# A change to a kernel

A Trainium2 kernel in raw Bass. Each change is traced through the code before it is run; then its result is given, and at the end why.

## The inputs

From the reference program:

~~~python
D_MODEL = 1024
BATCH = 1
SEQ = 1024
DEPTH = 1
GLA_HEADS = 4
GLA_DV = D_MODEL // GLA_HEADS
GLA_DK = GLA_DV // 2
GLA_RANK = 16
GLA_TAU = 16.0
GLA_CHUNK = 64
SWA_HD = 64
SWA_HEADS = D_MODEL // SWA_HD
SWA_KV_HEADS = 2
SWA_WINDOW = 128
ROPE_DIM = SWA_HD // 4
ROPE_THETA = 500000.0
D_FF = 2816
CONV_W = 3
N_BRANCH = 2
LN_EPS = 1e-5
RMS_EPS = 1e-6
ALPHA = (2.0 * DEPTH) ** 0.25
BETA = (8.0 * DEPTH) ** -0.25
N_MOD = 6
SPLITS = (
    GLA_HEADS * GLA_DK,
    GLA_HEADS * GLA_DK,
    GLA_HEADS * GLA_DV,
    GLA_HEADS * GLA_DV,
    GLA_RANK,
    SWA_HEADS * SWA_HD,
    SWA_KV_HEADS * SWA_HD,
    SWA_KV_HEADS * SWA_HD,
    N_BRANCH * D_MODEL,
)
D_IN = sum(SPLITS)
SPLIT_POINTS = tuple(int(v) for v in np.cumsum(SPLITS)[:-1])
_first_inputs = first_inputs
_narrow_inputs = first_inputs
DEPTH_2 = 2
GRID_W = 64
CTX_LEN = 256
N_EVEN = (DEPTH_2 + 1) // 2
N_ODD = DEPTH_2 // 2
NORM_EPS = 1e-6
ROPE_BASE = 10000.0
RET_HEADS = 8
RET_HD = 64
RWKV_HEADS = 8
def setup_inputs(seed=0):
    out = dict(first_inputs(seed))
    for name, value in second_inputs(seed + 1).items():
        if name != "x":
            out[name + "_2"] = value
    return out
def setup_inputs(seed=0):
    import zlib
    import numpy as np
    out = dict(_drawn_inputs(seed))
    spreads = {}
    factors = {}
    for name, (base, spread) in spreads.items():
        noise = np.random.default_rng([zlib.crc32(name.encode()), seed]).standard_normal(out[name].shape)
        drawn = base * np.exp(spread * noise) if base else spread * noise
        out[name] = __import__('jax').numpy.asarray(drawn.astype(out[name].dtype))
    for name, factor in factors.items():
        out[name] = (out[name] * factor).astype(out[name].dtype)
    return out
~~~

## The kernel

This version passes the check below. Parts that the changes do not touch are left out, as marked.

~~~python
import math
from collections import namedtuple
from contextlib import ExitStack, contextmanager
import numpy as np
import concourse.bass as bass
from concourse import mybir
F32 = mybir.dt.float32
I32 = mybir.dt.int32
U32 = mybir.dt.uint32
F32R = mybir.dt.float32r
ALU = mybir.AluOpType
ACT = mybir.ActivationFunctionType
AX_X = mybir.AxisListType.X
P = 128
D = 1024
KC = D // P
SEQ = 1024
# ... lines 18 to 20 left out
ALL = CTX + SEQ
# ... lines 22 to 25 left out
DMA = 16
@contextmanager
def stage(nc, name, *signals):
    sems = {s: nc.alloc_semaphore(f"{name}_{s}") for s in signals}
    with ExitStack() as mem:
        def sb(label, shape, dt=F32):
            return mem.enter_context(nc.sbuf_tensor(f"{name}_{label}", shape, dt))
        def ps(label, shape=(P, 512), dt=F32):
            return mem.enter_context(nc.psum_tensor(f"{name}_{label}", list(shape), dt))
        with nc.Block() as block:
            yield block, namedtuple("Signals", signals)(**sems), sb, ps
    nc.clear_and_free_semaphores(list(sems.values()))
    nc.all_engine_barrier()
# ... lines 39 to 49 left out
def gemm_units(s, sb, ps, hi, lo, w, strips, plan):
# ... lines 51 to 64 left out
    def load(eng, c):
# ... lines 66 to 124 left out
GH, GDK, GDV, CH = 4, 128, 256, 64
# ... lines 126 to 128 left out
def project_stage(nc, name, ident, parts, w, tiles, kinds, hi=None, lo=None, gates=None, alpha=1.0, affine=None, norm="rms", final=None):
# ... lines 130 to 135 left out
    with stage(nc, name, "const", "cols", "w0", "w1", "w2", "w3", "w_hi", "w_lo", "x_even", "x_odd", "silu", "gated", "turned", "y_hi", "y_lo", "mm", "r_out", "res_even", "res_odd", "var", "std", "normed", "root", "xn", "back", "h", "h_hi", "h_lo", "kept_even", "kept_odd") as (block, s, sb, ps):
# ... lines 137 to 174 left out
        def _(sp):
# ... lines 176 to 194 left out
            load_x(0)
            for k in range(KC):
# ... lines 197 to 203 stand in the diff
            load_res(1)
            in_order(step)
        @block.gpsimd
        def _(pool):
# ... lines 208 to 215 left out
            for m, k in enumerate(kinds):
                pool.dma_start(gate_rows[:, m], k.gate.partition_broadcast(P)).then_inc(s.const, DMA)
                for c, v in enumerate((k.scale, k.shift, k.weight)):
                    if v is not None:
                        pool.dma_start(cols[:, m, c, :], col_view(v), allow_slow_non_contiguous=True).then_inc(s.const, DMA)
            if affine:
                pool.dma_start(g_row[:], affine[0].partition_broadcast(P)).then_inc(s.const, DMA)
                pool.dma_start(b_row[:], affine[1].partition_broadcast(P)).then_inc(s.const, DMA)
            if final is not None:
                pool.dma_start(f_row[:], final.partition_broadcast(P)).then_inc(s.const, DMA)
# ... lines 226 to 230 left out
        def _(pe):
            def step(what, t):
                if what == "turn":
                    if gates:
                        pe.wait_ge(s.gated, t + 1)
# ... lines 236 to 266 left out
        def _(act):
# ... lines 268 to 274 left out
            def step(what, t):
# ... lines 276 to 297 left out
                if what == "h" and hi is not None:
# ... lines 299 to 304 left out
                    for k in range(KC):
                        act.activation(h[:, k, :], pb[k // 4][:, (k % 4) * P:(k % 4 + 1) * P], ACT.Identity,
                                       scale=cols[:, m, 0, k:k + 1], bias=cols[:, m, 1, k:k + 1])
# ... lines 308 to 315 left out
        def _(dve):
            def gated(t):
# ... lines 318 to 345 left out
            def step(what, t):
# ... lines 347 to 379 left out
                if what == "last":
                    dve.wait_ge(s.std, (t + 1) * n_norms)
# ... lines 382 to 399 left out
            gated(0)
            gated(1)
# ... lines 402 to 409 left out
def gla_stage(nc, ident, P1, w_lr, b_lr, norm_g, t_prefix, t_suffix, t_causal, YB, Y1):
    PERIOD = (("mask", 0), ("state_a", 0), ("gsum", 1), ("turn_q", 1), ("turn_k", 1), ("dmid", 1), ("exp", 1), ("attend", 0), ("kv_b", 0),
              ("mid", 1), ("gates", 0), ("silu", 1), ("ops", 1), ("kmid", 1), ("scores", 1), ("state_b", 0), ("square", 0), ("var", 0),
              ("kv_a", 1), ("y", 0), ("out", 0), ("load", 3))
    def in_order(part):
        for t in range(-1, NT):
            for what, later in PERIOD:
                if 0 <= t + later < NT:
# ... lines 418 to 424 stand in the diff
        yb = sb("yb", [P, 2, D])
        lr = sb("lr", [P, NT, 16])
# ... lines 427 to 445 left out
        S = sb("S", [P, 3, GH, GDV])
        sq = sb("sq", [P, GDV])
# ... lines 448 to 456 left out
        def _(sp):
            def part(what, t):
                if what != "load":
                    return
                if t >= 3:
                    sp.wait_ge(s.kv, 2 * (t - 3) + 2)
                    sp.wait_ge(s.gated, t - 2)
                sp.dma_start(x_all[:, t % 3], P1[t * P:(t + 1) * P, 0:C_LR]).then_inc((s.x0, s.x1, s.x2)[t % 3], DMA)
# ... lines 465 to 469 left out
            part("load", 0)
            sp.dma_start(causal[:], t_causal).then_inc(s.const, DMA)
            for h in range(GH):
                sp.dma_start(g_row[:, h, :], norm_g.partition_broadcast(P)).then_inc(s.const, DMA)
            part("load", 1)
            in_order(part)
        @block.gpsimd
        def _(pool):
            def load(t):
                par, tile = t % 2, slice(t * P, (t + 1) * P)
                if t >= 2:
                    pool.wait_ge(s.e_gate, t - 1)
                pool.dma_start(ga[:, par], P1[tile, C_GA:C_GB]).then_inc((s.ga_even, s.ga_odd)[par], DMA)
                pool.dma_start(gb[:, par], P1[tile, C_GB:C_GB + D]).then_inc((s.gb_even, s.gb_odd)[par], DMA)
                pool.dma_start(yb[:, par], YB[tile, :]).then_inc((s.gb_even, s.gb_odd)[par], DMA)
# ... lines 485 to 498 stand in the diff
            load(1)
            in_order(part)
            pool.wait_ge(s.stored_even, NT // 2 * DMA)
            pool.wait_ge(s.stored_odd, NT // 2 * DMA)
        @block.tensor
        def _(pe):
            def part(what, t):
# ... lines 506 to 540 left out
                if what in ("kv_a", "kv_b"):
                    half = slice(0, CH) if what == "kv_a" else slice(CH, P)
# ... lines 543 to 574 left out
            def part(what, t):
                par = t % 2
                if what == "exp":
                    act.wait_ge(s.gcum, t + 1)
                    if t >= 2:
                        act.wait_ge(s.state, 2 * t - 2)
                    act.activation(e_cum[:, par], bank[1][:], ACT.Exp).then_inc(s.cum_out, 1)
                    act.wait_ge(s.gsuf, t + 1)
                    if t:
                        act.wait_ge(s.ops, t)
                    act.activation(e_suf[:], bank[0][:], ACT.Exp).then_inc(s.e_cum, 1)
                if what == "mid":
                    act.wait_ge(s.dmid, t + 1)
                    if t:
                        act.wait_ge(s.kmid, t)
                    act.activation(e_up[:], dmid[:], ACT.Exp)
                    act.activation(e_dn[:], dmid[:], ACT.Exp, scale=-1.0).then_inc(s.e_mid, 1)
                if what == "silu":
                    x_in(act, t)
                    if t >= 2:
                        act.wait_ge(s.y, t - 1)
                    act.activation(eg[:, par, 0], x_all[:, t % 3, C_R:C_R + D], ACT.Silu)
                    act.wait_ge((s.ga_even, s.ga_odd)[par], (t // 2 + 1) * DMA)
                    act.activation(eg[:, par, 1], ga[:, par], ACT.Sigmoid).then_inc(s.e_gate, 1)
                    act.wait_ge((s.gb_even, s.gb_odd)[par], (t // 2 + 1) * (2 * DMA))
                    act.activation(gb[:, par], gb[:, par], ACT.Sigmoid).then_inc(s.b_gate, 1)
                if what == "square":
                    act.wait_ge(s.o_done, t + 1)
                    if t:
                        act.wait_ge(s.y, t)
                    for h in range(GH):
                        act.activation(sq[:], head(6, h), ACT.Square, accum_out=ss[:, h:h + 1])
                        act.drain()
                    act.sem_inc(s.sq, 1)
                    act.wait_ge(s.var, t + 1)
                    act.activation(rs[:], ss[:], ACT.Sqrt).then_inc(s.std, 1)
# ... lines 611 to 627 left out
        def _(dve):
            scale = float(GDK) ** -0.5
            def part(what, t):
# ... lines 631 to 637 left out
                if what == "ops":
# ... lines 639 to 649 left out
                    dve.scalar_tensor_tensor(qmid[:], bank[2][:], scale, e_up[:], ALU.mult, ALU.mult)
# ... lines 651 to 669 left out
                if what == "gates":
                    dve.wait_ge(s.e_gate, t + 1)
# ... lines 672 to 677 stand in the diff
                if what == "y":
                    dve.wait_ge(s.std, t + 1)
                    dve.reciprocal(rs[:], rs[:])
                    dve.drain()
                    if t >= 2:
                        dve.wait_ge((s.stored_even, s.stored_odd)[par], t // 2 * DMA)
# ... lines 684 to 689 stand in the diff
            dve.sem_inc(s.init, 1)
            dve.memset(S[:, 0], 0.0)
# ... lines 692 to 700 left out
ROPE_F = 8
# ... lines 702 to 739 left out
def in_stage(nc, ident, t_eye, padded, src, w_first, b_first, w_in, P1, pos, sinks, t_mask, t_first, t_freq, YB, conds, mods):
    with stage(nc, "g_in", "id_in", "zero", "pad_out", "c_in", "c_silu", "f0", "f1", "f2", "f3", "f4", "f5", "f6", "f7", "bias_T", "row_mm", "rows", "cond", "silu", "rows_in", "cols_T", "cols", "in_even", "in_odd", "var", "std", "xn", "in_T", "h", "h_hi", "h_lo",
# ... lines 742 to 761 left out
        rope = sb("rope", [P, 4, 18, ROPE_F])
# ... lines 763 to 1300 left out
def down_stage(nc, ident, fT, w, x_in, ctx, X2, gate, affine, kinds, hi, lo):
    blocks = len(PASSES) * FC
    after = blocks + 2
# ... lines 1304 to 1329 left out
        for what, lag in lags:
# ... lines 1331 to 1333 left out
    with stage(nc, "down", "const", "cols", "raw_even", "raw_odd", "f_hi", "w_hi", "f_lo", "w_lo", "mm", "evac", "x_even", "x_odd", "var", "std",
# ... lines 1335 to 1363 left out
        def _(sp):
            def load(b):
# ... lines 1366 to 1429 left out
        def _(act):
# ... lines 1431 to 1440 left out
            def piece(what, n):
# ... lines 1442 to 1446 left out
                if what == "back":
# ... lines 1448 to 1452 left out
                    for k in range(KC):
                        act.activation(h[:, k, :], pt[k // 4][:, (k % 4) * P:(k % 4 + 1) * P], ACT.Identity,
                                       scale=cols[:, m, 0, k:k + 1], bias=cols[:, m, 1, k:k + 1])
# ... lines 1456 to 1540 left out
U_RQ, U_RV, U_RZ, U_WZ, U_SHIFT, SHIFT_W, EVEN_IN = 0, 1024, 1536, 2048, 2560, 1792, 4352
HN, HD = 8, 64
# ... lines 1543 to 1610 left out
def retention_tables():
# ... lines 1612 to 1615 left out
    rope = np.zeros((ALL, 2, 32), np.float32)
    rope[:CTX, 0] = 1.0
    rope[CTX:, 0], rope[CTX:, 1] = np.cos(ang), np.sin(ang)
    sk, tq = np.arange(P)[:, None], np.arange(P)[None, :]
    dist = np.stack([np.maximum(tq - sk, 0), tq >= sk, np.maximum(sk - tq, 0), sk >= tq], 1).astype(np.float32)
# ... lines 1621 to 1623 left out
    return rope.reshape(ALL, 64), dist, q_pos, k_pos
def retention_stage(nc, ident, U2, decay, t_rope, t_dist, t_qpos, t_kpos, YB2):
    FIRST = (("rotate", 1), ("turn", 1), ("copy", 1), ("kd", 1), ("kv", 1), ("score", 1), ("keep", 1), ("silu", 1), ("am", 0), ("forward", 0), ("load", 5))
    SECOND = (("backward", 2), ("place", 2), ("qd", 2), ("out", 1), ("square", 0), ("var", 0), ("root", 0), ("y", 0), ("store", 0))
    def in_order(part):
        for t in range(-1, NTA):
# ... lines 1630 to 1635 left out
            if t == 4:
                part("q_exp", 0)
        for n in range(-2, NTA):
# ... lines 1639 to 1645 stand in the diff
        v = sb("v", [P, NTA, 512])
        z = sb("z", [P, NTA, 512])
        am = sb("am", [P, NTA, 2, 4, P])
# ... lines 1649 to 1655 left out
        dist = sb("dist", [P, 4, P])
        qpos = sb("qpos", [P, 2, P])
        kpos = sb("kpos", [P, 2])
        lg_all = sb("lg_all", [P, 2, HN])
        lg_half = sb("lg_half", [P, 2, 4])
        kdec = sb("kdec", [P, 2, HN, 1])
        gch = sb("gch", [P, 2, 4, 1])
# ... lines 1663 to 1668 left out
        sq = sb("sq", [P, HN, HD])
# ... lines 1670 to 1677 left out
        qk_in = (s.qk0, s.qk1, s.qk2, s.qk3)
        v_in = (s.v0, s.v1, s.v2, s.v3, s.v4)
        @block.sync
        def _(sp):
            def part(what, t):
                if what == "load":
                    if t >= 4:
                        sp.wait_ge(s.turned, t - 3)
                        sp.wait_ge(s.k_dec, t - 3)
                    sp.dma_start(qk[:, t % 4], U2[t * P:(t + 1) * P, 0:1024]).then_inc(qk_in[t % 4], DMA)
                if what == "store":
# ... lines 1689 to 1704 stand in the diff
            in_order(part)
            sp.wait_ge(s.stored_even, NTA // 2 * DMA)
            sp.wait_ge(s.stored_odd, NTA // 2 * DMA)
        @block.gpsimd
        def _(pool):
            def follow(to, of, d):
                pool.tensor_tensor(carry[:], kv[:, of, d], gch[:, d].broadcast_to([P, 4, HD]), ALU.mult)
                pool.drain()
# ... lines 1713 to 1718 stand in the diff
                if what == "backward" and 0 < t < NTA - 1:
                    follow(BWD_ORDER[t], BWD_ORDER[t - 1], 1)
                if what == "place":
                    u, par = BWD_ORDER[t], t % 2
                    if t >= 2:
                        pool.wait_ge(s.y_done, t - 1)
                    for a in range(2):
                        e = slice(a * HD, (a + 1) * HD)
                        if u:
                            pool.tensor_copy(st[e, par, 0, :, e], kv[e, u - 1, 0])
                        if t:
                            pool.tensor_copy(st[e, par, 1, :, e], kv[e, BWD_ORDER[t - 1], 1])
# ... lines 1731 to 1737 stand in the diff
            in_order(part)
        @block.tensor
        def _(pe):
            def part(what, t):
                if what == "turn":
# ... lines 1743 to 1745 left out
                    if t:
                        pe.wait_ge(s.qk, t)
                    for half, dst in ((0, pq), (512, pk)):
                        for b in range(4):
                            op = pe.transpose(dst[:, b, :], qk[:, t % 4, half + b * P:half + (b + 1) * P], ident[:])
# ... lines 1751 to 1760 left out
                if what == "score":
                    pe.wait_ge(s.qk, t + 1)
                    if t:
                        pe.wait_ge(s.am, t)
                    for h in range(HN):
                        half = slice(h % 2 * HD, (h % 2 + 1) * HD)
                        op = pe.matmul(pa[h % 2][:, h // 2, :], kT[half, t % 2, h // 2, :], qT[half, t, h // 2, :], start=True, stop=True)
                    op.then_inc(s.scores, 1)
                if what == "out":
# ... lines 1770 to 1782 left out
                    op.then_inc(s.y_done, 1)
            in_order(part)
        @block.scalar
        def _(act):
            def part(what, t):
                if what == "copy":
                    act.wait_ge(s.turned, t + 1)
                    if t >= 2:
                        act.wait_ge(s.scores, t - 1)
                    act.activation(qT[:, t], pq[:], ACT.Copy)
                    act.activation(kT[:, t % 2], pk[:], ACT.Copy).then_inc(s.qk, 1)
                if what == "keep":
                    act.wait_ge(s.kv, t + 1)
                    for d in range(2):
                        for a in range(2):
                            e = slice(a * HD, (a + 1) * HD)
                            op = act.activation(kv[e, t, d], pkv[d][e, :, e], ACT.Copy)
# ... lines 1800 to 1805 stand in the diff
                    act.drain()
                    act.sem_inc(s.dmat, 1)
                if what == "q_exp":
                    for d in range(2):
                        for b in range(4):
                            act.activation(qdec[:, d, b, :], qpos[:, d, :], ACT.Exp, scale=lg_half[:, d, b:b + 1])
                    act.drain()
                    act.sem_inc(s.q_exp, 1)
                if what == "silu" and t == NTA - 1:
                    act.wait_ge(s.z_in, DMA)
                    for n in range(NTA // 2):
                        op = act.activation(z[:, 2 * n:2 * n + 2], z[:, 2 * n:2 * n + 2], ACT.Silu)
                    op.then_inc(s.silu, 1)
                if what == "square":
                    act.wait_ge(s.y_done, t + 1)
                    if t:
                        act.wait_ge(s.y, t)
                    for h in range(HN):
                        act.activation(sq[:, h], po[t % 3][:, h // 2, h % 2 * HD:(h % 2 + 1) * HD], ACT.Square, accum_out=ss[:, h:h + 1])
                    act.drain()
                    act.sem_inc(s.sq, 1)
# ... lines 1827 to 1835 stand in the diff
            in_order(part)
        @block.vector
        def _(dve):
            def part(what, t):
                if what == "rotate":
                    dve.wait_ge(qk_in[t % 4], (t // 4 + 1) * DMA)
                    if t == NTC:
                        dve.wait_ge(s.rope, DMA)
                    heads = qk[:, t % 4].rearrange("p (h d) -> p h d", d=HD)
# ... lines 1845 to 1861 left out
                if what == "dist_mask":
                    dve.wait_ge(s.dmat, 1)
# ... lines 1864 to 1913 left out
def rwkv_prep_stage(nc, ident, U2, U2q, w0, w2, a0, a2, kk_w, ka, rk_w, PC, PD, t_feats, t_decay, w1, b1, f1, w2h, b2, f2, w3, t_fwd, KS):
# ... lines 1915 to 1953 left out
        for what, n in order():
# ... lines 1955 to 1965 left out
    with stage(nc, "prep", "const", "rows_in", "x_even", "x_odd", "near_even", "near_odd", "mixed", "keyed", "root", "tanh", "turned", "tT",
# ... lines 1967 to 1975 left out
        sq = sb("sq", [P, HN, HD])
# ... lines 1977 to 1991 left out
        dec = ws[:, 5 * SEQ:6 * SEQ].rearrange("p (b c) -> p b c", b=2)
# ... lines 1993 to 2037 left out
            def part(what, t):
                if what == "front":
                    sp.dma_start(feats[0:33], t_feats).then_inc(s.f_const, DMA)
                    sp.dma_start(w1s[:], w1).then_inc(s.f_const, DMA)
                    load_near(0)
                    load_x(0)
                    load_dec(0)
                    load_dec(1)
                    load_near(1)
                    load_x(1)
                if what == "mix":
                    store_rv(t)
                    if t + 2 < NTA:
                        load_near(t + 2)
                if what == "scale" and t + 2 < NT:
                    load_dec(t + 2)
                if what == "scale" and t == NT - 1:
                    load_w(0)
                    load_w(1)
                if what == "dots" and t + 2 < NTA:
                    load_x(t + 2)
                if what == "spec_out" and t % 4 == 3 and t // 4 + 2 < FCH:
                    load_w(t // 4 + 2)
# ... lines 2061 to 2067 left out
            def part(what, t):
                par = t % 2
                if what == "dots":
                    pool.wait_ge(s.scaled_out, t + 1)
                    pool.wait_ge(s.k_done, t + 1)
                    tile, done = slice(t * P, (t + 1) * P), (s.stored_even, s.stored_odd)[par]
                    pool.dma_start(PC[tile, 1024:1536], okk[:, par]).then_inc(done, DMA)
                    pool.dma_start(PC[tile, 1536:], dots[:, par]).then_inc(done, DMA)
                    pool.dma_start(PD[:, tile, :].rearrange("d p n -> p d n"), od[:, par].rearrange("p d a n -> p d (a n)")).then_inc(done, DMA)
                if what == "spec_out":
                    pool.wait_ge(s.s_out, t + 1)
                    fr, o, n = t // 4, t // 2 % 2, t % 2
                    pool.dma_start(KS[o, fr * P:(fr + 1) * P, n * 2 * HYW:(n + 1) * 2 * HYW], so[:, par].rearrange("p a c -> p (a c)")).then_inc((s.ks_even, s.ks_odd)[par], DMA)
# ... lines 2081 to 2085 left out
        def _(pe):
            def part(what, t):
# ... lines 2088 to 2123 left out
                if what == "lora":
# ... lines 2125 to 2127 left out
                    for n, d in ((0, 0), (0, 1), (1, 0), (1, 1)):
                        half = slice(d * 64, (d + 1) * 64)
# ... lines 2130 to 2143 left out
            def part(what, t):
                par = t % 2
                if what == "sine":
                    act.wait_ge(s.arg, t + 1)
                    act.activation(hid, arg, ACT.Sin).then_inc(s.sine, 1)
                if what == "low":
                    act.wait_ge(s.mixed, t + 1)
                    if t:
                        act.wait_ge(s.turned, t)
                    act.activation(td[:, 0, :], x[:, par, 1536:1664], ACT.Tanh)
                    act.activation(td[:, 1, :], x[:, par, 1664:1792], ACT.Copy)
                    act.drain()
                    act.sem_inc(s.tanh, 1)
                    if t:
                        act.wait_ge(s.ring, 4 * t)
                    act.wait_ge(s.turned, t + 1)
                    act.activation(tT[:], pt, ACT.Copy).then_inc(s.tT, 1)
                if what == "norm":
                    act.wait_ge(s.keyed, t + 1)
                    for h in range(HN):
                        act.activation(sq[:, h], kk[:, h], ACT.Square, accum_out=ss[:, h])
                    act.drain()
                    act.activation(ss[:], ss[:], ACT.Sqrt).then_inc(s.root, 1)
                if what == "lora_out":
                    act.wait_ge(s.lora_b, t + 1)
                    act.activation(sg[:], sg[:], ACT.Sigmoid).then_inc(s.sig, 1)
                    act.drain()
                    if t >= 2:
                        act.wait_ge((s.stored_even, s.stored_odd)[par], t // 2 * (3 * DMA))
                    act.activation(od[:, par, :, 0], sg[:, 0], ACT.Copy, scale=-math.exp(-0.5)).then_inc(s.scaled_out, 1)
                if what == "spec_out":
                    act.wait_ge(s.s_mm, t + 1)
                    if t >= 2:
                        act.wait_ge(s.s_out, t - 1)
                    act.activation(odd[:, par], acc[:, 2 * par + 1], ACT.Copy).then_inc(s.odd_out, 1)
# ... lines 2179 to 2292 left out
        before = (j < t) if d == 0 else (j > t)
# ... lines 2294 to 2306 left out
def rwkv_stage(nc, ident, PC, PD, t_sums, t_ends, t_pairs, t_level, t_eye16, AD, TD, RW, U2, ln_w, ln_b, YB2):
# ... lines 2308 to 2311 left out
    halves = [slice(0, HD), slice(HD, P)]
# ... lines 2313 to 2315 left out
    for u in DONE[2:NTA - 2]:
        GATED.append(max(GATED[-1] + 1, last_unit[u] + 2))
# ... lines 2318 to 2326 stand in the diff
    LATER = ("y_end", "y_load_z", "y_center", "y_square", "y_bonus")
    sums_at = PERIOD.index(("T1_out", 0))
    ENDING = tuple(p for p in PERIOD[:sums_at] if p[0] not in LATER) + PERIOD[sums_at:sums_at + 1]
# ... lines 2330 to 2336 stand in the diff
        if count > 0:
            eng.wait_ge(sem, count)
# ... lines 2339 to 2348 left out
        for what, n in FINAL:
# ... lines 2350 to 2357 left out
    def half(image, g):
        return image.rearrange("(h g x) -> g h x", g=2, x=HALF_IMAGE)[g, :, 0:HD * HD].rearrange("h (p t) -> p h t", p=HD)
# ... lines 2360 to 2366 stand in the diff
        xd = sb("xd", [P, 2, 3, 512])
        sums = sb("sums", [P, 2, P])
# ... lines 2369 to 2389 left out
        X = sb("X", [P, HN, HD])
# ... lines 2391 to 2396 left out
        yx = sb("yx", [P, 2, 512])
        yo = sb("yo", [P, 512])
        yv = sb("yv", [P, HN, HD])
        yz = sb("yz", [P, 512])
        yw = sb("yw", [P, 2, 512])
        ydots = sb("ydots", [P, 2, HN, 1])
        ymeans = sb("ymeans", [P, 2, HN, 1])
        yvars = sb("yvars", [P, 2, HN, 1])
        by_head = lambda t: t.rearrange("p (h d) -> p h d", d=HD)
        own_in, own_z = {K8: s.y_in_8, K9: s.y_in_9}, {K8: s.y_in_z_8, K9: s.y_in_z_9}
        other_in = lambda n: xd[:, n - K8, 2] if n >= K8 else yo[:]
        v_in = lambda n: by_head(xd[:, n - K8, 0]) if n >= K8 else yv[:]
        z_in = lambda n: xd[:, n - K8, 1] if n >= K8 else yz[:]
# ... lines 2410 to 2418 left out
        def _(sp):
            sp.dma_start(sums[:], t_sums.rearrange("d p t -> p d t")).then_inc(s.summing, DMA)
            sp.dma_start(ends[:], t_ends.rearrange("d p n -> p d n")).then_inc(s.summing, DMA)
            def part(what, n, i, d):
                if what == "load_in":
# ... lines 2424 to 2434 left out
                    if n == 1:
                        sp.wait_ge(s.init, 1)
                        for k in range(2):
                            for c in range(2):
                                for g, rs in enumerate(halves):
                                    sp.dma_start(half(TD[c][k], g), T0[rs, k]).then_inc(s.zeroed, DMA)
                    if n == 2:
                        sp.dma_start(yw[:, 0], ln_w.partition_broadcast(P)).then_inc(s.y_const, DMA)
                        sp.dma_start(yw[:, 1], ln_b.partition_broadcast(P)).then_inc(s.y_const, DMA)
# ... lines 2444 to 2447 left out
                if what == "tri_out":
                    sp.wait_ge(s.a_out, n * HN + HN)
                    wait(sp, (s.dg_f, s.dg_b)[d], i * DMA)
                    for g, rs in enumerate(halves):
                        sp.dma_start(half(AD[d], g), A[rs, n % 4, :, 0, rs]).then_inc((s.a_st_f, s.a_st_b)[d], DMA)
# ... lines 2453 to 2465 left out
                if what == "inv_in":
# ... lines 2467 to 2469 left out
                    for k, dst in enumerate((T0, TT0)):
                        for g, rs in enumerate(halves):
                            sp.dma_start(dst[rs, d], half(TD[d][k], g)).then_inc((s.t_in_f, s.t_in_b)[d], DMA)
                if what == "y_load":
                    tile = slice(i * P, (i + 1) * P)
                    if n >= 2:
                        sp.wait_ge((s.y_stored_even, s.y_stored_odd)[n % 2], n // 2 * DMA)
                    if n >= K8:
                        sp.wait_ge(s.ew, UNITS)
# ... lines 2479 to 2489 stand in the diff
                        sp.wait_ge(s.ew, UNITS)
                        sp.wait_ge(s.gsum, 2 * UNITS)
                        sp.wait_ge(s.y_bonus, n - 1)
                    else:
                        wait(sp, s.y_done, n)
                    for dst, src in ((v_in(n).rearrange("p h d -> p (h d)"), PC[tile, 512:1024]), (ydots[:, d, :, 0], PC[tile, 1536:1536 + HN]), (z_in(n), U2[tile, U_WZ:U_SHIFT])):
                        sp.dma_start(dst, src).then_inc(own_z[n] if n >= K8 else s.y_in_z, DMA)
            in_order(part)
        @block.gpsimd
        def _(pool):
# ... lines 2500 to 2502 left out
            def part(what, n, i, d):
                if what == "gain" and n >= 2:
                    pool.wait_ge(s.exps, 2 * n + 2)
                    wait(pool, s.mc, n - 3)
                    pool.tensor_tensor(gain[:, n % 4], ecol[:, (n - 2) % 4, :, 0], ecol[:, n % 4, :, 1], ALU.mult)
                    pool.drain()
                    pool.sem_inc(s.gain, 1)
# ... lines 2510 to 2521 stand in the diff
                    pool.tensor_tensor(vf, vf, yw[:, 1], ALU.add)
                    pool.drain()
                    pool.sem_inc(s.y_bonus, 1)
                if what == "y_end":
                    pool.wait_ge(s.y_done, n + 1)
                    pool.dma_start(YB2[i * P:(i + 1) * P, 512:1024], yx[:, d]).then_inc((s.y_stored_even, s.y_stored_odd)[d], DMA)
            in_order(part)
            pool.wait_ge(s.stored_f, NTA * DMA)
            pool.wait_ge(s.stored_b, NTA * DMA)
            pool.wait_ge(s.y_stored_even, NTA // 2 * DMA)
            pool.wait_ge(s.y_stored_odd, NTA // 2 * DMA)
        @block.tensor
        def _(pe):
            pe.wait_ge(s.summing, 2 * DMA)
            def part(what, n, i, d):
# ... lines 2537 to 2547 left out
                if what in ("turn0", "turn1"):
                    first, turned = (0, s.turned0) if what == "turn0" else (2, s.turned1)
                    pe.wait_ge(s.ew, n + 1)
                    pe.wait_ge(s.exps, 2 * n + 2)
# ... lines 2552 to 2644 left out
        def _(act):
            act.wait_ge(s.init, 1)
            def part(what, n, i, d):
# ... lines 2648 to 2693 left out
                if what == "T2_out":
# ... lines 2695 to 2699 left out
                if what == "u_out":
                    act.wait_ge(s.u_mm, n + 1)
                    act.activation(U[:], ru[:], ACT.Copy).then_inc(s.u_out, 1)
                if what == "out_out":
                    act.wait_ge(s.o_mm, n + 1)
                    if n:
                        act.wait_ge((s.stored_f, s.stored_b)[1 - d], ((n - 1) // 2 + 1) * DMA)
# ... lines 2707 to 2713 stand in the diff
                    else:
                        act.wait_ge(s.y_in_z, (n + 1) * (3 * DMA))
                    act.activation(z_in(n), z_in(n), ACT.Silu).then_inc(s.y_silu, 1)
                if what == "y_root":
                    act.wait_ge(s.y_var, n + 1)
                    act.activation(yvars[:, d], yvars[:, d], ACT.Sqrt).then_inc(s.y_std, 1)
            in_order(part)
        @block.vector
        def _(dve):
# ... lines 2723 to 2728 left out
            def substitute(d, first, last):
                tri, got = dg[:, d], inv[:, d, 0]
                for m in range(first, last):
                    j = m if d == 0 else BASE - 1 - m
                    ts, cs = (slice(j + 1, BASE), slice(0, j)) if d == 0 else (slice(0, j), slice(j + 1, BASE))
# ... lines 2734 to 2740 left out
            def part(what, n, i, d):
# ... lines 2742 to 2787 left out
                if what in ("X0_out", "X1_out"):
# ... lines 2789 to 2792 left out
                if what in ("T0_out", "T1_out"):
# ... lines 2794 to 2801 left out
                    dve.sem_inc(s.tt_out, 1)
                yn, ymean, yvar = yx[:, d], ymeans[:, d], yvars[:, d]
# ... lines 2804 to 2813 stand in the diff
                    dve.drain()
# ... lines 2815 to 2822 stand in the diff
                    dve.reciprocal(yvar, yvar)
                    dve.drain()
                    dve.tensor_tensor(yn.rearrange("p (h d) -> p h d", d=HD), yn.rearrange("p (h d) -> p h d", d=HD), yvar.broadcast_to([P, HN, HD]), ALU.mult)
# ... lines 2826 to 2832 stand in the diff
                    dve.drain()
                    dve.tensor_tensor(yn, yn, z_in(n), ALU.mult).then_inc(s.y_done, 1)
# ... lines 2835 to 2842 left out
def hyena_tables():
# ... lines 2844 to 2849 left out
    decay = np.exp(-t * deltas).astype(np.float32)
# ... lines 2851 to 2857 left out
    before, behind = np.ones((P, NT), np.float32), np.ones((P, NT), np.float32)
    before[0, 0] = 0.0
# ... lines 2860 to 3022 left out
FWD_BLOCKS, CONV_BLOCKS = 4 * FCH, 8 * FCH
TURN_FROM, PAIRS = 3, 9
INVERSE = [(q, h) for h in range(2) for q in range(3)] + [(q, h) for q in range(3, 8) for h in range(2)]
Block = namedtuple("Block", "order f n r q half t")
def hyena_na_stage(nc, ident, t_fwdb, t_inv, VX, KS, hy_bias, ZO, U3, KV3, BIAS, NA):
# ... lines 3028 to 3034 left out
    def block_at(c):
# ... lines 3036 to 3039 left out
        q, half = INVERSE[b - FWD_BLOCKS]
# ... lines 3041 to 3052 left out
    with stage(nc, "mix", "z_in", "z_hi", "z_lo", "w_0", "w_1", "w_2", "w_3", "conv_mm", "t_hi", "t_lo", "odd_out", "read", "ks_even", "ks_odd", "ks_read", "prod", "mixed", "b_row", "zb", "g_even", "g_odd",
# ... lines 3054 to 3174 left out
        def _(pool):
# ... lines 3176 to 3200 left out
            def store_rows(n):
                hp, half = divmod(n, 2)
# ... lines 3203 to 3510 left out
    rope, dist, q_pos, k_pos = retention_tables()
    sums, ends, pairs, level, eye16 = rwkv_tables()
    feats, decay, fwd, inv, fwdb = hyena_tables()
# ... lines 3514 to 3530 left out
    YB, Y1, X1, X2 = (scratch(n, SEQ, D) for n in ("YB", "Y1", "X1", "X2"))
    U2 = scratch("U2", ALL, EVEN_IN)
# ... lines 3533 to 3535 left out
    RW = scratch("RW", 2, ALL, 512)
# ... lines 3537 to 3594 left out
~~~

## The check

Each version is built for the chip and then run in the instruction-level simulator with its race detector on. The run must end, and the outputs must be finite and agree with the reference within bounds. A version can fail by a data race, a semaphore race, a deadlock, NaN or inf, wrong values, a read of memory that it has not written, or a refusal by the build. The simulator fills memory that was never written with NaN and refuses most reads of bytes that still belong to an earlier tile.

## Change 1, to the kernel above

~~~diff
--- before.py
+++ after.py
@@ -197,7 +197,7 @@
                 if k >= 4:
                     sp.wait_ge(s.w_lo, k - 3)
                 sp.dma_start(raw_of(k), w_v[:, k, :]).then_inc(w_in[k % 4], DMA)
-                if k == 3:
+                if k == 0:
                     load_x(1)
             sp.wait_ge(s.w_lo, KC)
             load_res(0)
@@ -418,7 +418,7 @@
                     part(what, t + later)
     with stage(nc, "gla", "const", "init", "lr_in", "w_in", "x0", "x1", "x2", "ga_even", "ga_odd", "gb_even", "gb_odd", "lrT", "lrT_c", "z",
                "ln", "g", "qT", "kT", "gcum", "cum_out", "gsuf", "e_cum", "dmid", "e_mid", "ops", "kmid", "scores", "masked", "kv", "state", "o_done",
-               "sq", "var", "std", "e_gate", "gated", "b_gate", "b_free", "y", "stored_even", "stored_odd") as (block, s, sb, ps):
+               "sq", "var", "std", "e_gate", "gated", "b_gate", "b_free", "y", "added", "stored_even", "stored_odd") as (block, s, sb, ps):
         x_all = sb("x_all", [P, 3, C_LR])
         ga = sb("ga", [P, 2, D])
         gb = sb("gb", [P, 2, D])
@@ -485,14 +485,8 @@
             def part(what, t):
                 par = t % 2
                 if what == "out":
-                    pool.wait_ge(s.b_gate, t + 1)
-                    pool.tensor_tensor(yb[:, par], yb[:, par], gb[:, par], ALU.mult)
-                    pool.drain()
-                    pool.wait_ge(s.y, t + 1)
-                    yf = y[:, par].rearrange("p h v -> p (h v)")
-                    pool.tensor_tensor(yf, yf, yb[:, par], ALU.add)
-                    pool.drain()
-                    pool.dma_start(Y1[t * P:(t + 1) * P, :], yf).then_inc((s.stored_even, s.stored_odd)[par], DMA)
+                    pool.wait_ge(s.added, t + 1)
+                    pool.dma_start(Y1[t * P:(t + 1) * P, :], y[:, par].rearrange("p h v -> p (h v)")).then_inc((s.stored_even, s.stored_odd)[par], DMA)
                     if t + 2 < NT:
                         load(t + 2)
             load(0)
@@ -672,6 +666,8 @@
                     dve.tensor_tensor(eg[:, par, 1], eg[:, par, 1], g_row[:].rearrange("p h v -> p (h v)"), ALU.mult)
                     dve.drain()
                     dve.tensor_tensor(eg[:, par, 0], eg[:, par, 0], eg[:, par, 1], ALU.mult).then_inc(s.gated, 1)
+                    dve.wait_ge(s.b_gate, t + 1)
+                    dve.tensor_tensor(yb[:, par], yb[:, par], gb[:, par], ALU.mult)
                 if what == "var":
                     dve.wait_ge(s.sq, t + 1)
                     dve.tensor_scalar(ss[:], ss[:], 1.0 / GDV, 1e-6, ALU.mult, ALU.add).then_inc(s.var, 1)
@@ -684,6 +680,9 @@
                     for h in range(GH):
                         op = dve.scalar_tensor_tensor(y[:, par, h, :], head(6, h), rs[:, h:h + 1], eg[:, par, 0, h * GDV:(h + 1) * GDV], ALU.mult, ALU.mult)
                     op.then_inc(s.y, 1)
+                    dve.drain()
+                    yf = y[:, par].rearrange("p h v -> p (h v)")
+                    dve.tensor_tensor(yf, yf, yb[:, par], ALU.add).then_inc(s.added, 1)
                     dve.drain()
             dve.memset(lrT[:], 1.0)
             dve.drain()
@@ -1639,7 +1638,7 @@
             for what, later in SECOND:
                 if 0 <= n + later < NTA:
                     part(what, n + later)
-    with stage(nc, "ret", "const", "rope", "z_in", "exps", "dec", "kdec", "gch", "dmat", "q_exp", "qk0", "qk1", "qk2", "qk3", "v0", "v1", "v2", "v3", "v4",
+    with stage(nc, "ret", "const", "pos_in", "rope", "z_in", "exps", "dec", "kdec", "gch", "dmat", "q_exp", "qk0", "qk1", "qk2", "qk3", "v0", "v1", "v2", "v3", "v4",
                "rot", "turned", "qk", "k_dec", "kv", "kv_out", "scores", "am", "silu", "state", "q_dec", "y_done", "sq", "var", "std", "y",
                "stored_even", "stored_odd") as (block, s, sb, ps):
         qk = sb("qk", [P, 4, 1024])
@@ -1689,16 +1688,14 @@
                     u = BWD_ORDER[t]
                     sp.wait_ge(s.y, t + 1)
                     sp.dma_start(YB2[u * P:(u + 1) * P, 0:512], y[:, t % 2].rearrange("p h d -> p (h d)")).then_inc((s.stored_even, s.stored_odd)[t % 2], DMA)
-            for a in range(2):
-                half = decay.rearrange("d (b a) -> a d b", a=2)[a]
-                sp.dma_start(lg_half[a * HD:(a + 1) * HD], half.partition_broadcast(HD), allow_slow_non_contiguous=True).then_inc(s.const, DMA)
+            part("load", 0)
             sp.dma_start(lg_all[:], decay.partition_broadcast(P)).then_inc(s.const, DMA)
             sp.dma_start(kpos[:], t_kpos).then_inc(s.const, DMA)
-            part("load", 0)
-            sp.dma_start(dist[:], t_dist).then_inc(s.const, DMA)
-            sp.dma_start(qpos[:], t_qpos.partition_broadcast(P)).then_inc(s.const, DMA)
             for n in range(4):
                 sp.dma_start(v[:, 2 * n:2 * n + 2], U2[2 * n * P:(2 * n + 2) * P, 1024:1536].rearrange("(t p) n -> p t n", p=P)).then_inc(v_in[n], DMA)
+                if n == 0:
+                    sp.dma_start(dist[:], t_dist).then_inc(s.pos_in, DMA)
+                    sp.dma_start(qpos[:], t_qpos.partition_broadcast(P)).then_inc(s.pos_in, DMA)
                 if n < 3:
                     part("load", n + 1)
             sp.dma_start(v[:, 8:10], U2[8 * P:10 * P, 1024:1536].rearrange("(t p) n -> p t n", p=P)).then_inc(s.v4, DMA)
@@ -1713,6 +1710,9 @@
                 pool.tensor_tensor(kv[:, to, d], kv[:, to, d], carry[:], ALU.add)
                 pool.drain()
             def part(what, t):
+                if what == "forward" and t == 0:
+                    pool.wait_ge(s.qk, 2)
+                    pool.dma_start(z[:], U2[:, U_RZ:U_WZ].rearrange("(t p) n -> p t n", p=P)).then_inc(s.z_in, DMA)
                 if what == "forward" and t:
                     pool.wait_ge(s.kv_out, t + 1)
                     follow(t, t - 1, 0)
@@ -1731,7 +1731,6 @@
                     pool.drain()
                     pool.sem_inc(s.state, 1)
             pool.dma_start(rp[:], t_rope[CTX:].rearrange("(t p) (c f) -> p t c f", p=P, c=2)).then_inc(s.rope, DMA)
-            pool.dma_start(z[:], U2[:, U_RZ:U_WZ].rearrange("(t p) n -> p t n", p=P)).then_inc(s.z_in, DMA)
             pool.memset(st[:], 0.0)
             pool.drain()
             pool.wait_ge(s.gch, 1)
@@ -1800,6 +1799,7 @@
                     act.drain()
                     act.sem_inc(s.kv_out, 1)
                 if what == "dist_exp":
+                    act.wait_ge(s.pos_in, 2 * DMA)
                     for d in range(2):
                         for h in range(HN):
                             act.activation(dtmp[:, d, h, :], dist[:, 2 * d, :], ACT.Exp, scale=lg_all[:, d, h:h + 1])
@@ -1827,9 +1827,12 @@
                 if what == "root":
                     act.wait_ge(s.var, t + 1)
                     act.activation(rs[:, :, 0], ss[:], ACT.Sqrt).then_inc(s.std, 1)
-            act.wait_ge(s.const, 6 * DMA)
-            act.activation(lg_all[:], lg_all[:], ACT.Exp)
-            act.activation(lg_half[:], lg_half[:], ACT.Exp).then_inc(s.exps, 1)
+            act.wait_ge(s.const, 2 * DMA)
+            for a in range(2):
+                e = slice(a * HD, (a + 1) * HD)
+                act.activation(lg_half[e], lg_all[e].rearrange("p d (b a) -> p a d b", a=2)[:, a], ACT.Exp)
+            act.drain()
+            act.activation(lg_all[:], lg_all[:], ACT.Exp).then_inc(s.exps, 1)
             act.wait_ge(s.dec, 1)
             act.activation(kdec[:], kdec[:], ACT.Exp).then_inc(s.kdec, 1)
             act.activation(gch[:, :, :, 0], lg_half[:], ACT.Exp, scale=float(P)).then_inc(s.gch, 1)
@@ -2318,9 +2321,9 @@
     END, K8, K9 = UNITS - 1, NTA - 2, NTA - 1
     BY_TILE = [(h + 4 * (g ^ turn), g) for turn in range(2) for h in range(HN // 2) for g in range(2)]
     PERIOD = (("inv_in", 0), ("keep", -1), ("right", -1), ("X2", -1), ("right_out", -1), ("X2_out", -1), ("tri_in", 1), ("turn1", 2), ("solve0", 1), ("solve1", 1), ("y_var", 1),
-              ("T2", -1), ("turn1_out", 2), ("T2_out", -1), ("y_silu", 1), ("y_root", 1), ("turn0", 2), ("X0", 0), ("X0_out", 0), ("u", -1), ("turn0_out", 2),
+              ("T2", -1), ("turn1_out", 2), ("T2_out", -1), ("y_silu", 1), ("y_gain", 1), ("y_root", 1), ("turn0", 2), ("X0", 0), ("X0_out", 0), ("u", -1), ("turn0_out", 2),
               ("pairs0", 2), ("T0", 0), ("solve2", 1), ("pairs1", 2), ("u_out", -1), ("pairs0_out", 2), ("load_in", 3), ("y_load", 0), ("pairs2", 2),
-              ("T0_out", 0), ("out", -1), ("pairs1_out", 2), ("solve3", 1), ("pairs3", 2), ("pairs2_out", 2), ("y_scale", 1), ("X1", 0),
+              ("T0_out", 0), ("out", -1), ("pairs1_out", 2), ("solve3", 1), ("pairs3", 2), ("pairs2_out", 2), ("y_scale", 1), ("y_bias", 1), ("X1", 0), ("y_sum", 0),
               ("m", -1), ("sums", 3), ("flip", 1), ("inv_out", 1), ("pairs3_out", 2), ("X1_out", 0), ("before", 3), ("load_v", 2), ("scale", 0), ("out_out", -1), ("sums_out", 3),
               ("m_out", -1), ("y_end", 1), ("y_load_z", 0), ("y_center", 0), ("y_square", 0), ("y_bonus", 0), ("T1", 0), ("late", 3), ("late_out", 3), ("gain", 3), ("T1_out", 0),
               ("weigh", 3), ("tri_out", 2))
@@ -2330,7 +2333,7 @@
     ENDING += tuple(p for p in PERIOD if p[0] in LATER) + PERIOD[sums_at + 1:]
     FINAL = (("y_load", K8), ("y_load_z", K8), ("y_load_z", K9), ("y_var", K8 - 1), ("y_center", K8), ("y_bonus", K8), ("y_bonus", K9),
              ("keep", END), ("right", END), ("X2", END), ("right_out", END), ("X2_out", END), ("T2", END), ("T2_out", END),
-             ("y_silu", K8 - 1), ("y_root", K8 - 1), ("y_scale", K8 - 1), ("y_end", K8 - 1), ("u", END), ("u_out", END),
+             ("y_silu", K8 - 1), ("y_gain", K8 - 1), ("y_bias", K8 - 1), ("y_root", K8 - 1), ("y_scale", K8 - 1), ("y_end", K8 - 1), ("u", END), ("u_out", END),
              ("y_square", K8), ("y_silu", K8), ("y_silu", K9), ("y_var", K8), ("out", END), ("out_out", END), ("y_root", K8), ("y_scale", K8), ("y_load", K9), ("y_end", K8),
              ("y_center", K9), ("y_square", K9), ("y_var", K9), ("y_root", K9), ("y_scale", K9), ("y_end", K9))
     def wait(eng, sem, count):
@@ -2360,7 +2363,7 @@
     with stage(nc, "rwkv", "summing", "const", "init", "in_f", "in_b", "v_f", "v_b", "gsum", "before", "exps", "gain", "ew", "turned0", "turned1", "turned_out", "cleared", "amat", "a_out", "mc",
                "zeroed", "a_st_f", "a_st_b", "dg_f", "dg_b", "solved", "flipped", "t_st_f", "t_st_b", "t_in_f", "t_in_b",
                "x_mm", "x_out", "x_last", "t_mm", "tt_out", "tf_out", "tf_last", "r_mm", "r_out", "u_mm", "u_out", "o_mm", "o_out", "m_mm", "m_out", "stored_f", "stored_b",
-               "y_const", "y_in", "y_in_z", "y_in_8", "y_in_9", "y_in_z_8", "y_in_z_9", "y_centered", "y_squared", "y_silu", "y_bonus", "y_var", "y_std", "y_done", "y_stored_even", "y_stored_odd") as (block, s, sb, ps):
+               "y_const", "y_in", "y_in_z", "y_in_8", "y_in_9", "y_in_z_8", "y_in_z_9", "y_centered", "y_squared", "y_silu", "y_half", "y_bonus", "y_biased", "y_var", "y_std", "y_done", "y_stored_even", "y_stored_odd") as (block, s, sb, ps):
         xr = sb("xr", [P, 512])
         xk = sb("xk", [P, 512])
         v = sb("v", [P, 4, 512])
@@ -2479,11 +2482,13 @@
                         sp.wait_ge(s.gsum, 2 * UNITS)
                     else:
                         wait(sp, s.y_var, n)
-                    got = own_in[n] if n >= K8 else s.y_in
                     sp.wait_ge(s.stored_f, (i + 1) * DMA)
                     sp.wait_ge(s.stored_b, (BWD_ORDER.index(i) + 1) * DMA)
-                    sp.dma_start(yx[:, d], RW[0, tile, :]).then_inc(got, DMA)
-                    sp.dma_start(other_in(n), RW[1, tile, :]).then_inc(got, DMA)
+                    if n >= K8:
+                        sp.dma_start(yx[:, d], RW[0, tile, :]).then_inc(own_in[n], DMA)
+                        sp.dma_start(other_in(n), RW[1, tile, :]).then_inc(own_in[n], DMA)
+                    else:
+                        sp.dma_start(yx[:, d], RW[0, tile, :]).then_inc(s.y_half, DMA)
                 if what == "y_load_z":
                     tile = slice(i * P, (i + 1) * P)
                     if n >= K8:
@@ -2510,12 +2515,15 @@
                 if what == "out_out":
                     pool.wait_ge(s.o_out, n + 1)
                     pool.dma_start(RW[d, tokens(i, d), :], O[:]).then_inc((s.stored_f, s.stored_b)[d], DMA)
-                if what == "y_bonus":
+                if what == "y_sum":
+                    pool.wait_ge(s.y_half, (n + 1) * DMA)
+                    pool.dma_start(yx[:, d], RW[1, i * P:(i + 1) * P, :], accum_op=ALU.add).then_inc(s.y_in, DMA)
+                if what == "y_bias":
+                    pool.wait_ge(s.y_bonus, n + 1)
+                    pool.dma_start(yv[:].rearrange("p h d -> p (h d)"), ln_b.partition_broadcast(P), accum_op=ALU.add).then_inc(s.y_biased, DMA)
+                if what == "y_bonus" and n >= K8:
                     pool.wait_ge(s.y_const, 2 * DMA)
-                    if n >= K8:
-                        pool.wait_ge(own_z[n], 3 * DMA)
-                    else:
-                        pool.wait_ge(s.y_in_z, (n + 1) * (3 * DMA))
+                    pool.wait_ge(own_z[n], 3 * DMA)
                     pool.tensor_tensor(v_in(n), v_in(n), ydots[:, d].broadcast_to([P, HN, HD]), ALU.mult)
                     pool.drain()
                     vf = v_in(n).rearrange("p h d -> p (h d)")
@@ -2707,7 +2715,19 @@
                     act.activation(O[:], ru[:], ACT.Copy).then_inc(s.o_out, 1)
                 if what == "y_square":
                     act.wait_ge(s.y_centered, n + 1)
-                    act.activation(by_head(other_in(n)), yx[:, d].rearrange("p (h d) -> p h d", d=HD), ACT.Square).then_inc(s.y_squared, 1)
+                    if n >= K8:
+                        act.activation(by_head(other_in(n)), yx[:, d].rearrange("p (h d) -> p h d", d=HD), ACT.Square).then_inc(s.y_squared, 1)
+                    else:
+                        for h in range(HN):
+                            act.activation(yo[:, h * HD:(h + 1) * HD], yx[:, d, h * HD:(h + 1) * HD], ACT.Square, accum_out=yvars[:, d, h])
+                        act.drain()
+                        act.sem_inc(s.y_squared, 1)
+                if what == "y_gain":
+                    act.wait_ge(s.y_in_z, (n + 1) * (3 * DMA))
+                    for h in range(HN):
+                        act.activation(yv[:, h], yv[:, h], ACT.Copy, scale=ydots[:, d, h])
+                    act.drain()
+                    act.sem_inc(s.y_bonus, 1)
                 if what == "y_silu":
                     if n >= K8:
                         act.wait_ge(own_z[n], 3 * DMA)
@@ -2804,10 +2824,10 @@
                 if what == "y_center":
                     if n >= K8:
                         dve.wait_ge(own_in[n], 2 * DMA)
+                        dve.tensor_tensor(yn, yn, other_in(n), ALU.add)
+                        dve.drain()
                     else:
-                        dve.wait_ge(s.y_in, (n + 1) * (2 * DMA))
-                    dve.tensor_tensor(yn, yn, other_in(n), ALU.add)
-                    dve.drain()
+                        dve.wait_ge(s.y_in, (n + 1) * DMA)
                     dve.tensor_reduce(ymean[:, :, 0], yn.rearrange("p (h d) -> p h d", d=HD), AX_X, ALU.add)
                     dve.drain()
                     dve.tensor_scalar(ymean, ymean, 1.0 / HD, None, ALU.mult)
@@ -2815,8 +2835,9 @@
                     dve.tensor_tensor(yn.rearrange("p (h d) -> p h d", d=HD), yn.rearrange("p (h d) -> p h d", d=HD), ymean.broadcast_to([P, HN, HD]), ALU.subtract).then_inc(s.y_centered, 1)
                 if what == "y_var":
                     dve.wait_ge(s.y_squared, n + 1)
-                    dve.tensor_reduce(yvar[:, :, 0], by_head(other_in(n)), AX_X, ALU.add)
-                    dve.drain()
+                    if n >= K8:
+                        dve.tensor_reduce(yvar[:, :, 0], by_head(other_in(n)), AX_X, ALU.add)
+                        dve.drain()
                     dve.tensor_scalar(yvar, yvar, 1.0 / HD, 64e-5, ALU.mult, ALU.add).then_inc(s.y_var, 1)
                 if what == "y_scale":
                     dve.wait_ge(s.y_std, n + 1)
@@ -2826,7 +2847,10 @@
                 if what == "y_end":
                     dve.drain()
                     dve.tensor_tensor(yn, yn, yw[:, 0], ALU.mult)
-                    dve.wait_ge(s.y_bonus, n + 1)
+                    if n >= K8:
+                        dve.wait_ge(s.y_bonus, n + 1)
+                    else:
+                        dve.wait_ge(s.y_biased, (n + 1) * DMA)
                     dve.drain()
                     dve.tensor_tensor(yn, yn, v_in(n).rearrange("p h d -> p (h d)"), ALU.add)
                     dve.wait_ge(s.y_silu, n + 1)
~~~

### Trace

1. Hunks in order.
- project: `load_x(1)` moves from k == 3 to k == 0.
- gla: new semaphore `added`; pool's multiply and add on `yb`, `gb`, `y` move to the vector engine.
- ret: new `pos_in`; `dist`/`qpos` DMAs move to it; `lg_half` is computed from `lg_all`; `const` target goes 6 to 2; the `z` DMA moves into pool `forward` 0.
- rwkv schedule: `y_gain`, `y_bias`, `y_sum` added to PERIOD, and two of them to FINAL; semaphores `y_half`, `y_biased`.
- rwkv loads: for n < K8 one plain load of `yx` plus an accumulating DMA from `RW[1]`.
- rwkv pool: `y_bonus` only for n >= K8; `y_bias` accumulates `ln_b` into `yv` by DMA.
- rwkv scalar: `y_square` uses `accum_out` into `yvars`; `y_gain` scales `yv` and increments `y_bonus`.
- rwkv vector: `y_center`, `y_var`, `y_end` split on n >= K8.

2. project. Could the earlier `load_x(1)` overwrite something? It is the first load into the odd half, following `load_x(0)`, and its increments stay on its own semaphore. The body of `load_x` is left out; only its place in the SP queue moves.

3. gla, who reads `yb` and when. `gb` and `yb` both increment `gb_even/odd`. The scalar engine waits `(t // 2 + 1) * (2 * DMA)` before `b_gate`, so at t=0 the count is 32 and both have landed. The vector engine then waits `b_gate` t+1, which covers the new read of `yb`. The product is separated from the add by the drain after `reciprocal`, and `y` is separated by the added drain after `s.y`. Reload: pool waits `added` t+1 and then runs `load(t + 2)`; at t=0 this follows the final reads of `yb[:,0]` and `gb[:,0]`. `e_gate` still guards `ga`.

4. gla, deadlock? `gates` t needs `silu` t, which PERIOD issues in iteration t-1. That needs loads issued in `out` t-2, after `added` t-1 from iteration t-2. At t=2: load(2) follows tile 0's add, and the vector engine reaches gates 2 in iteration 2. No cycle; for t=7, load(7) comes from `out` 5.

5. ret constants. Before: two `lg_half`, `lg_all`, `kpos`, `dist`, `qpos` make six. Now `lg_all` and `kpos` make two, so `act.wait_ge(s.const, 2 * DMA)` covers exactly these. `lg_half[e]` takes `lg_all[e]` as "p d (b a) -> p a d b" at a: shape [64, 2, 4], head 2b+a, the same heads as the former DMA. The in-place `Exp` of `lg_all` comes after a drain, and `exps` after both. `dist` is guarded by the `pos_in` wait of 32. `qpos` is read in `q_exp` at t == 4; `dist_exp` must precede `am`, which consumes the masks, and on one queue its wait covers `qpos`. The exact place of `dist_exp` is left out.

6. ret `z`. Pool waits `qk` 2, which comes from copies 0 and 1, fed by transposes. The scalar prelude passes `gch` without pool, so the wait can be met. The single DMA meets `z_in` >= 16 before `Silu` at t = NTA-1.

7. rwkv sum. `y_half` reaches (n+1)*16 after the `RW[0]` load, then pool issues the accumulate into the same bytes. The Trainium skill allows accumulation during a DMA only from GpSimd and asks that the earlier DMA's semaphore be awaited; both hold. `stored_f` and `stored_b` were awaited by SP before `y_half`. The vector engine waits `y_in` (n+1)*16: one increment per tile now, so the count agrees.

8. rwkv variance. `accum_out` writes `yvars[:, d, h]`, drained before `y_squared`; the vector engine scales it after the wait. `yo` is scratch for n < K8, and K8's `other_in` is in `xd`. K9's load is later than these. The counts agree.

9. Who orders `yw`? SP issues `yw[:, 0]` and `yw[:, 1]` at load_in n == 2, each adding 16 to `y_const`. The only printed wait is pool's `pool.wait_ge(s.y_const, 2 * DMA)`, inside `y_bonus`. Before, that ran for n = 0. Pool's later work in the same period, such as `gain`, ran behind it. Now the block is `if what == "y_bonus" and n >= K8`, so the wait first occurs in FINAL.

10. Does anything else order that read for n = 0? On the vector engine `y_scale` waits only `y_std`, and `y_end` drains, then reads `yw[:, 0]` before waiting `y_biased`. `y_std` comes from the scalar engine, behind `y_var`, and behind `y_in_z` and `y_in`, semaphores of other DMAs. The later SP loads share the queue with the `yw` load, but the Trainium skill's DMA page says completion is not FIFO per issuing engine and a later DMA's semaphore says nothing of an earlier one. `y_bias` reads `ln_b` from DRAM and does not wait on `y_const`. On the printed lines the read of `yw[:, 0]` at tiles 0 to 7 has no order against its DMA write. Vector lines 2742 to 2787 and SP lines 2444 to 2447 are left out and might hold such a wait.

11. `y_bonus` now has two incrementers. Scalar adds for tiles 0 to 7 in `y_gain`; pool adds for 8 and 9. FINAL lists `("y_bonus", K8), ("y_bonus", K9)` before `("y_gain", K8 - 1)`. SP's load_z for K8 = 8 waits `y_bonus` >= 7, met by gains 0 to 6. Pool then finishes tile 8 and adds one, giving 8 with gain 7 still pending: nothing orders pool behind it. SP's load_z for K9 waits >= 8 and may pass on that.

12. Consequence of step 11. K9's load writes `ydots[:, 1]`, while gain 7 reads `ydots[:, 1]` as its scale. Pool's `y_bias` 7 also waits >= 8, so its accumulate into `yv` may start while `y_gain` 7 is still writing `yv`. This is both an ambiguous wait and unordered access, but only in FINAL.

13. Deadlock in FINAL? `y_bias` 7 sits behind pool's bonus 8 and 9; load_z K9 needs 8 increments, obtainable from gain 7 or bonus 8. No cycle shows.

14. Weighing. Step 9 is met first: at tile 0, on every schedule, the vector engine reads `yw[:, 0]` with no printed wait for its load. Step 11 is second, a semaphore race at the tail that also leads to data races on `ydots` and `yv`. The forecast is failure, most likely a data race, with a semaphore race the close alternative should a left-out line order `yw`.

Verdict before the run: it fails with a data race (chance of passing: 8 in 100).

### Result

The version failed with a data race.

~~~text
RaceCondition: Single-core race (core 0)
WRITE(rwkv_ydots) without proper synchronization with prior op READ(rwkv_ydots) which is Activation instruction #2101, but this WRITE is only synchronized with Activation instructions through #2086. The current op is SDMA packets on HWDGE queue of SP (qSPDynamicHW) engines 0,1,2,3,4,5,6,7,8,9,10,11,12,13,14,15 (#873 on engine 0).
Prior Instruction I-29086 : ACT Activation wait:S[rwkv_y_in_z]>=384 out=[dt.float32@rwkv_yv_set:[[512, 128], [1, 64]]] in=[dt.float32@rwkv_yv_set:[[512, 128], [1, 64]], 0, dt.float32@rwkv_ydots_set+8:[[16, 128], [1, 1]], 0] func=ActivationFunctionType.Copy 
Current Instruction I-22288 :  SP DMACopy out=[dt.float32@rwkv_ydots_set+8:[[16, 128], [1, 8]]] in=[dt.float32@PC_set+396800:[[1544, 128], [1, 8]]] queue=qSPDynamicHW mode=Copy oob_is_err=True cce_op=AluOpType.bypass single_packet=False ant_dge_precooked=True  update:S[rwkv_y_in_z_9]+=16
~~~

## Trying a fix

Steps 11 and 12: Activation #2101, waiting `y_in_z` >= 384 = 8 * 48, is `y_gain` 7; the SP copy updating `y_in_z_9` is `y_load_z` K9 into `ydots[:, 1]`. Pool's tile-8 increment replaced gain 7's. Pool must count only behind all eight gains.

~~~diff
--- before.py
+++ after.py
@@ -2530,4 +2530,5 @@
                     pool.tensor_tensor(vf, vf, yw[:, 1], ALU.add)
                     pool.drain()
+                    pool.wait_ge(s.y_bonus, n)
                     pool.sem_inc(s.y_bonus, 1)
                 if what == "y_end":
~~~

Pool now adds for tile 8 only at count 8, so `y_load_z` K9 and `y_bias` 7 pass only after gain 7; tile 9 follows at 9. The counts stay 1 to 10. Gain 7 needs `y_load_z` 7, issued earlier, and nothing printed that pool issues behind the new wait, so no cycle shows. The `yw` reads of step 10 drew no message before this point. Another race at the tail, or one through left-out lines, is the remaining risk. Chance of passing: 84 in 100.

The patched version passed the check.

The run confirms that holding pool's tile-8 increment behind count 8 clears the report and brings no deadlock; nothing was run on a chip. The patch cures the fault: `y_bonus` >= 8 now needs gain 7, for the `ydots` load and for `y_bias` 7 alike. Pool's tile 9 must come after gain 7 in any case, since it waits, through `own_z`, for the load that may overwrite `ydots[:, 1]` only after that gain. The run did not test the other hunks alone.

## Why change 1 failed

The rule, where each increment adds one: a wait for at least a count covers the increments meant only if every other increment of that semaphore is ordered after the wait or after those increments. Pool's tile-8 increment was ordered after neither SP's wait nor gain 7's increment. In the passing kernel pool alone read `ydots` and incremented `y_bonus`, in tile order, so 8 covered tile 7. A chip is exposed too: the Trainium skill's overview calls unsynchronised access a real hazard. Wrong values on a chip: not run.

The trace in hindsight. The wrong cause was ranked first. Steps 11 and 12 hold the real one.

Step 10 is false: "a later DMA's semaphore says nothing of an earlier one". The Trainium skill's DMA page says that of a later k = 1 DMA after a k = 16 one; each increment lands only after all earlier writes of its SDMA engine. The `yw` and `yx` loads span 128 partitions, so likely 16 engines each, and `y_half` then covers `yw`. That `y_load` follows `load_in` 2 rests on left-out lines.

Step 14's "met first: at tile 0, on every schedule" is false: the report is at tiles 7 and 9, and the patched version passes with the `yw` lines unchanged.

To carry over. When a change moves part of a semaphore's increments to another engine, recount each wait on it with either writer's increments arriving before the other's last one, as far as nothing orders them, and check which buffer that wait releases.
